# A change to a kernel

A Trainium2 kernel in raw Bass. Each change is traced through the code before it is run; then its result is given, and at the end why.

## The inputs

From the reference program:

~~~python
D_MODEL = 1024
BATCH = 1
SEQ = 256
DEPTH = 1
MEM_LEN = 256
MEM_HEADS = 4
MEM_HEAD_DIM = D_MODEL // MEM_HEADS
A_HEADS = 8
A_HEAD_DIM = 64
A_WIDTH = A_HEADS * A_HEAD_DIM
MOBA_BLOCK = 256
MOBA_TOPK = 3
B_HEADS = 4
B_QK_DIM = 64
B_V_DIM = 2 * B_QK_DIM
B_QK_WIDTH = B_HEADS * 2 * B_QK_DIM
B_WIDTH = B_HEADS * B_V_DIM
MIX_WIDTH = A_WIDTH + B_WIDTH
IN_WIDTH = 3 * A_WIDTH + 2 * B_QK_WIDTH + B_WIDTH
IN_SPLITS = [A_WIDTH, 2 * A_WIDTH, 3 * A_WIDTH, 3 * A_WIDTH + B_QK_WIDTH, 3 * A_WIDTH + 2 * B_QK_WIDTH]
N_ATT_HEADS = A_HEADS + B_HEADS
REL_BUCKETS = 32
REL_MAX_DIST = 128
D_FF = -(-8 * D_MODEL // (3 * 256)) * 256
Q_BLOCK = 128
EPS = 1e-6
NEG_INF = -1e30
DEPTH_2 = 2
N_A = DEPTH_2 // 2
N_B = DEPTH_2 - N_A
N_MEM = 256
HEAD_DIM = 64
RWKV_HEADS = 12
RWKV_DIM = RWKV_HEADS * HEAD_DIM
MEM_DIM = MEM_HEADS * HEAD_DIM
MIX_WIDTH_2 = RWKV_DIM + MEM_DIM
DECAY_LORA = 64
AAA_LORA = 64
MV_LORA = 32
GATE_LORA = 128
A_IN = RWKV_IN + MEM_DIM
MLA_HEADS = 12
def setup_inputs(seed=0):
    out = dict(first_inputs(seed))
    for name, value in second_inputs(seed + 1).items():
        if name != "x":
            out[name + "_2"] = value
    return out
def setup_inputs(seed=0):
    import zlib
    import numpy as np
    out = dict(_drawn_inputs(seed))
    spreads = {}
    factors = {'moba_out_g': 3.377,
     'diff_subln_g': 3.821,
     'cross_norm_g': 8.0,
     'mem_norm_g': 8.0,
     'ffn_norm_g': 3.448,
     'mem_norm_g_2': 8.0,
     'a_norm1_g_2': 2.951,
     'a_aaa_bias_2': 3.092,
     'a_lnx_g_2': 6.161,
     'a_lnx_b_2': 4.619,
     'a_norm2_g_2': 3.496,
     'kv_norm_g_2': 8.0,
     'kv_latent_g_2': 8.0,
     'b_norm1_g_2': 8.0,
     'b_q_norm_g_2': 8.0,
     'b_norm2_g_2': 4.796,
     'final_norm_g_2': 2.857}
    for name, (base, spread) in spreads.items():
        noise = np.random.default_rng([zlib.crc32(name.encode()), seed]).standard_normal(out[name].shape)
        drawn = base * np.exp(spread * noise) if base else spread * noise
        out[name] = __import__('jax').numpy.asarray(drawn.astype(out[name].dtype))
    for name, factor in factors.items():
        out[name] = (out[name] * factor).astype(out[name].dtype)
    return out
~~~

## The kernel

This version passes the check below. Parts that the changes do not touch are left out, as marked.

~~~python
import math
import numpy as np
import concourse.bass as bass
from concourse import mybir
F32 = mybir.dt.float32
F32R = mybir.dt.float32r
I32 = mybir.dt.int32
ACT = mybir.ActivationFunctionType
ALU = mybir.AluOpType
AX = mybir.AxisListType
P = 128
S = 256
NT = S // P
D = 1024
KT = D // P
FF = 2816
NPAIR = FF // 256
# ... lines 18 to 22 left out
RING = 4
UNIT = 2048
# ... lines 25 to 36 left out
class Signal:
    def __init__(self, nc, name, step=1, **stages):
        self.sem, self.step = nc.alloc_semaphore(name), step
        self.first, self.count, at = {}, stages, 0
        for stage, n in stages.items():
            self.first[stage] = at
            at += n
    def at(self, stage, n):
        assert 0 <= n < self.count[stage], (stage, n)
        return self.sem, self.step * (self.first[stage] + n + 1)
    def all(self, stage):
        return self.at(stage, self.count[stage] - 1)
# ... lines 49 to 51 left out
    def at(self, chain, n):
        return self.chains[chain].at("all", n)
# ... lines 54 to 59 left out
        self.engine, self.sem, self.n = engine, nc.alloc_semaphore(name), 0
# ... lines 61 to 101 left out
def schedule():
    units, of = [], {}
    for name, job in JOBS.items():
        of[name] = []
        if len(job) == 2:
# ... lines 107 to 111 left out
            for pair in range(NPAIR):
                for k0 in (0, 4):
                    of[name].append((len(units), k0, 4))
                    units.append(("pair", gate_up, pair, k0))
                if pair:
                    way_back(pair - 1)
            way_back(NPAIR - 1)
            continue
        w, nk, c0, width, _ = job
        pitch = 256 if (width <= 256 and nk == KT) else 512 if width <= 512 else width
        per = min(nk, UNIT // pitch)
        for k in (range(nk - per, -1, -per) if name[:4] == "aout" else range(0, nk, per)):
            n = min(per, nk - k)
            of[name].append((len(units), k, n))
            units.append(("part", w, k, n, c0, width, pitch))
    return units, of
SHIFTED = [b for pairs in AIN_PAIRS for pair in pairs for b in pair if b < SHB]
# ... lines 129 to 145 left out
TURNS = {"mix": FULL, "mem": FULL, "mixed": FULL, "mem2": FULL, "lat": [(0, 0, 2), (1, 0, 2)],
         "qlat": [(0, 0, 4), (1, 0, 4)], "bmix": [(0, 6, 2), (1, 6, 2)]}
SPLITS = {"cross": 1, "ffn0": 1, "n1": 1, "ffn1": 1, "kvb": 2, "ffn2": 1}
class Kernel:
# ... lines 150 to 155 left out
    def signals(self):
# ... lines 157 to 161 left out
        self.loaded = [nc.alloc_semaphore(f"weights_loaded_{s}") for s in range(RING)]
# ... lines 163 to 189 left out
        self.added = Signal(nc, "residual_added", **{n: KT // 2 for n in stages})
# ... lines 191 to 196 left out
        wide = dict(mix=1, ffn0=1, n1=2, ffn1=1, ffn2=1)
        self.diag = Signal(nc, "inverse_rms_diagonal", **wide)
# ... lines 199 to 217 left out
        self.blocks = Signal(nc, "channel_blocks_made", **{n: (0 if n in ("ff2", "ain4") else 3 if n[:2] == "ff" else 1)
                                                           for n in JOBS if n in RESIDUAL or n == "ff2" or n in BY_CHANNELS or n[:3] == "ain"})
        self.kept_v = Signal(nc, "heads_kept_by_dve", **{n: 2 if n[:2] == "in" else 1 for n in BY_CHANNELS})
        self.kept_a = Signal(nc, "heads_kept_by_act", **{n: 1 for n in BY_CHANNELS if n[:2] != "in"})
        self.mem_normed = Signal(nc, "memory_rows_normed", mem=2)
        self.raw_made = Signal(nc, "raw_channels", ain=11)
# ... lines 224 to 229 stand in the diff
        self.hid_hi = Signal(nc, "hidden_hi", **each)
        self.hid_lo = Signal(nc, "hidden_lo", **each)
        self.ht_turned = Signal(nc, "heads_turned", mk0=1, mk1=1, v=4, m1=1, l=12)
        self.ht_v = Signal(nc, "heads_by_dve", l=6)
# ... lines 234 to 249 left out
    def rw_signals(self):
# ... lines 251 to 253 left out
        self.pe_once = Signal(nc, "pe_products", mixcols=1, cols=1, up=12, squares=1, gate=3, norms=3, rk=3)
# ... lines 255 to 258 left out
        self.dve_once = Signal(nc, "dve_made", neg=1, mixcols=1, table=1, lam=3, masks=6, cols=3, scans=6, nrm=2,
# ... lines 260 to 293 left out
    def work(self, name, kb, shape, dtype=F32):
        size = 4 * int(np.prod(shape[1:]))
        assert kb * KB + size <= self.arena_size, (name, kb * KB + size, self.arena_size)
        return self.nc.alloc_sbuf_tensor_at(name, shape, dtype, offset=int(self.arena + kb * KB))
    def memory(self):
        nc = self.nc
        ring_at = nc.sbuf_base + (-nc.sbuf_base) % 64
        self.sb("ring_place", [P, RING * UNIT + 16])
        self.w_raw = nc.alloc_sbuf_tensor_at("w_raw", [P, RING, UNIT], F32, offset=ring_at)
        self.w_lo = nc.alloc_sbuf_tensor_at("w_lo", [P, RING, UNIT], F32R, offset=ring_at)
        self.w_hi = self.sb("w_hi", [P, RING, UNIT], F32R)
        self.x, self.xn = self.sb("x", [P, KT, S]), self.sb("xn", [P, NT, D])
        at = nc.sbuf_base + (-nc.sbuf_base) % 64
# ... lines 307 to 312 stand in the diff
        self.gains = [self.sb(f"gain_{b}", [P, RW]) for b in range(2)]
        self.gcols, self.gn1 = self.sb("gain_columns", [P, KT * len(CHANNEL_GAINS)]), self.sb("gain_columns_n1", [P, KT])
        self.R = self.sb("inverse_rms_rows", [P, 2, S])
        self.ones, self.mean_col = self.sb("ones", [P, P]), self.sb("mean_column", [P, 2])
        self.ch_ms, self.ch_rstd = self.sb("channel_mean_squares", [P, 8, 4]), self.sb("channel_inverse_rms", [P, 8, 4])
        self.ident, self.minus_half = self.sb("ident", [P, P]), self.sb("minus_half", [P, 16])
        self.cols = self.sb("cols", [P, 64])
# ... lines 320 to 334 left out
        work = self.work
# ... lines 336 to 339 left out
        self.bank = [nc.alloc_psum_tensor(f"bank{b}", [P, 512], F32)[:, :] for b in range(8)]
# ... lines 341 to 364 left out
        self.cross_kT = work("cross_kT", 8, [P, KT, S])
        self.cqT = work("cross_qT", 48, [P, KT, S])
        self.mem_kT = [work(f"mem_kT_{n}", 4 * n, [P, 2, S]) for n in range(2)]
        self.mem_v = [work(f"mem_v_{n}", 4 * n + 2, [P, NT, S]) for n in range(2)]
# ... lines 369 to 374 stand in the diff
        self.gate_up, self.head_of_t = work("gate_up", 83, [P, RW]), work("head_of_t", 87, [RW_HEADS, RW])
        self.raw = [g[:, 0:2 * S].rearrange("p (k t) -> p k t", k=2) for g in self.gains]
        self.sh, self.qmT = work("shifted", 48, [P, SHB, S]), work("memory_queries", 94, [P, 2, S])
        self.kk, self.lr = work("removal_key", 68, [P, RWB, S]), work("learning_rate", 74, [P, RWB, S])
# ... lines 379 to 423 left out
    def turn_target(self, stage):
        return {"mix": (self.XH, self.XL), "mem": (self.MH, self.ML), "mem2": (self.MH, self.ML), "lat": (self.LH, self.LL),
# ... lines 426 to 439 left out
    def split_target(self, stage, part):
        return (self.KH, self.KL) if (stage, part) == ("kvb", 0) else (self.XH, self.XL)
    def rstd_cols(self, stage):
        if stage in ROW_NORMS:
# ... lines 444 to 484 left out
        at, w = {"a": (0, 64), "b": (512, P), "c": (0, 256), "l": (0, 64)}.get(tag, (RW, 64))
# ... lines 486 to 503 left out
        which, pair, _ = LATENT_TURNS[n]
# ... lines 505 to 507 left out
    def col(self, name, b):
        return self.cols[:, COL_OF[name] + b:COL_OF[name] + b + 1]
# ... lines 510 to 517 left out
def recurrence_order():
# ... lines 519 to 527 left out
    beside = [[("rhs", 0), ("low", 0)], [("u", 0), ("low", 1)], [("state", 0), ("low", 2)], [("values", 1), ("rhs", 1), ("low", 3)],
              [("u", 1), ("low", 4)], [("before", 0), ("y", 0), ("low", 5)], [("state", 1), ("variance", 0), ("low", 6)],
              [("before", 1), ("y", 1), ("low", 7)], [("values", 2), ("rhs", 2)], [("variance", 1), ("low", 8)]]
    for level in range(1, LEVELS + 1):
        order += [("first", 2, level), ("first", 3, level)] + [(piece, n, 0) for piece, n in beside.pop(0)]
        order += [("second", 2, level), ("second", 3, level)] + [(piece, n, 0) for piece, n in beside.pop(0)]
    order += [(piece, n, 0) for piece, n in (
# ... lines 535 to 540 stand in the diff
    return key_side(c + 1)
def made_side(c, q):
    return removal_side(c + q)
def out_parts(c):
    return [(c, 0, RWB)] if c < NC - 1 else [(c, 4, RWB), (c + 1, 0, 4)]
def tensor_program(k):
    nc, PE, bank, ident = k.nc, k.nc.tensor, k.bank, k.ident[:, :]
    def matmul(out, lhs, rhs, start, stop):
        return nc.tensor.matmul(out, lhs, rhs, start=start, stop=stop)
# ... lines 550 to 552 left out
    def turns(stage, groups, *after):
        for sem, value in after:
            PE.wait_ge(sem, value)
        for n in groups:
            tok, k0, m = TURNS[stage][n]
            b = bank[k.turn_bank(stage, n)]
            for j in range(m):
                t = nc.tensor.transpose(b[:, j * P:(j + 1) * P], k.turn_source(stage, tok, k0 + j), ident)
            t.then_inc(k.turned.sem, 1)
    known = set()
    def turned_ready(stage, tok, kk, low):
        n = next(n for n, g in enumerate(TURNS[stage]) if g[0] == tok and g[1] <= kk < g[1] + g[2])
        if (stage, n, low) not in known:
            known.add((stage, n, low))
            PE.wait_ge(*(k.ch_lo if low else k.ch_hi).at(stage, n))
    def split_ready(stage, part, kk, low):
        if (stage, part, kk, low) not in known:
            known.add((stage, part, kk, low))
            PE.wait_ge(*(k.x_lo if low else k.x_hi).at(stage, KT * part + kk))
    PASSES = ((0, k.w_hi), (0, k.w_lo), (1, k.w_hi))
    def product(name, i, x, turned=None, split=None):
        u, k0, n = k.of[name][i]
        _, _, _, _, _, width, pitch = k.units[u]
        banks, first, final = JOBS[name][4], i == 0, i == len(k.of[name]) - 1
        s, segs = u % RING, [(c, min(512, width - c)) for c in range(0, width, 512)]
        PE.wait_ge(k.hi_done, u + 1)
        for tok in range(NT):
            for p_, (low, w) in enumerate(PASSES):
                if tok == 0 and p_ == 1:
                    PE.wait_ge(k.lo_done, u + 1)
                for kk in range(n):
                    if turned is not None:
                        turned_ready(turned, tok, k0 + kk, low)
                    if split is not None:
                        split_ready(split[0], split[1], k0 + kk, low)
                    for c, cw in segs:
                        m = matmul(bank[banks[tok * len(segs) + c // 512]][:, 0:cw], x[low][:, k0 + kk, tok * P:(tok + 1) * P],
                                   w[:, s, kk * pitch + c:kk * pitch + c + cw], first and p_ == 0 and kk == 0,
# ... lines 591 to 595 left out
        low, w = PASSES[p_]
# ... lines 597 to 620 left out
    def job(name, x, turned=None, split=None):
        for i in range(len(k.of[name])):
            product(name, i, x, turned, split)
    def channel_block(out, u, cols, k0, n, pitch, x, start, stop, turned=None, split=None):
        s = u % RING
        for p_, (low, w) in enumerate(PASSES):
            for kk in range(n):
                if turned is not None:
                    for tok in range(NT):
                        turned_ready(turned, tok, k0 + kk, low)
                if split is not None:
# ... lines 632 to 637 stand in the diff
        _, _, _, _, _, width, pitch = k.units[u]
        first, final, tiles = i == 0, i == len(k.of[name]) - 1, width // P
        PE.wait_ge(k.lo_done, u + 1)
        for m_ in range(tiles):
            m = channel_block(k.product_block(name, m_), u, m_ * P, k0, n, pitch, x, first and m_ % 2 == 0,
                              final and m_ % 2 == 1, turned, split)
# ... lines 644 to 649 left out
    def channel_job(name, x, turned=None, split=None):
        for i in range(len(k.of[name])):
            channel_product(name, i, x, turned, split)
    def mean_squares(stage):
        PE.wait_ge(*k.sums.all(stage))
        for j in range(2 if stage == "n1" else 1):
            for tok in range(NT):
                c = 2 * j + tok
                m = matmul(bank[7][:, c:c + 1], k.R[:, j, tok * P:(tok + 1) * P], k.mean_col[:, 0:1], True, True)
# ... lines 659 to 673 left out
    def heads_turned(stage, blocks, banks=(4, 5, 6, 7), freed=()):
# ... lines 675 to 736 left out
    X, M, L, Q = (k.XH, k.XL), (k.MH, k.ML), (k.LH, k.LL), (k.QH, k.QL)
# ... lines 738 to 743 left out
    first_products(X)
# ... lines 745 to 751 left out
    channel_product("in1", 0, X)
    PE.wait_ge(k.line_kept, 1)
    broadcast("mix")
    channel_product("in1", 1, X)
    beside = ["in2", "in3", "in4", "in5", "ck0", "ck1", "cv0", "cv1"]
    unit = one_unit(beside, {n: X if n[0] == "i" else M for n in beside}, "in0", {"ck0": "mem"})
    unit()
    kept("in1")
    def beside_a(i):
# ... lines 761 to 769 left out
        if i == 4:
            PE.wait_ge(*k.dve_once.at("cols", 1))
# ... lines 772 to 796 left out
    PE.wait_ge(*k.added.at("cross", 1))
    channel_product("cq0", 0, X, split=("cross", 0))
    channel_product("cq0", 1, X, split=("cross", 0))
    PE.wait_ge(*k.added.at("cross", 3))
    channel_product("cq1", 0, X)
    mean_squares("cross")
    channel_product("cq1", 1, X)
# ... lines 804 to 854 left out
    PE.wait_ge(*k.ht_a.all("mk1"))
    def feed_forward(n):
        name, stage = f"ff{n}", f"ffn{n}"
        def gates_and_values(pair, i):
            u, k0, nk = k.of[name][2 * pair + i]
# ... lines 860 to 868 stand in the diff
                        mean_squares(stage)
            m.then_inc(k.used, 1)
        def rows_back(pair):
            u, _, nk = k.of[name + "d"][pair]
# ... lines 873 to 879 left out
            for tok in range(NT):
                for half in range(2):
                    for p_, (low, w) in enumerate(PASSES):
                        if low and tok == half == 0:
                            PE.wait_ge(*k.hid_lo.at(name, pair))
                        for kk in range(nk):
                            m = matmul(bank[4 + 2 * tok + half][:, :], (k.HH, k.HL)[low][:, pair % 2, kk, tok * P:(tok + 1) * P],
                                       w[:, u % RING, kk * D + 512 * half:kk * D + 512 * half + 512], False,
                                       pair == NPAIR - 1 and p_ == 2 and kk == nk - 1)
                    if pair == NPAIR - 1:
                        m.then_inc(k.last_made.sem, 1)
            if pair < NPAIR - 1:
                m.then_inc(k.used, 1)
        def way_back(pair):
            u, _, nk = k.of[name + "d"][pair]
# ... lines 895 to 897 left out
            if pair == 0:
                PE.wait_ge(k.hi_done, u + 1)
                PE.wait_ge(*k.hid_hi.at(name, pair))
                for p_ in (0, 2, 1):
# ... lines 902 to 904 left out
                    for m_ in range(KT):
                        for kk in range(nk):
                            m = matmul(k.product_block(name, m_), w[:, u % RING, kk * D + m_ * P:kk * D + (m_ + 1) * P],
# ... lines 908 to 912 left out
            for m_ in range(KT):
                for p_, (low, w) in enumerate(PASSES):
                    if m_ == 0 and low:
                        PE.wait_ge(*k.hid_lo.at(name, pair))
                    for kk in range(nk):
                        m = matmul(k.product_block(name, m_), w[:, u % RING, kk * D + m_ * P:kk * D + (m_ + 1) * P],
                                   (k.HH, k.HL)[low][:, pair % 2, kk, :], False,
                                   pair == NPAIR - 1 and p_ == 2 and kk == nk - 1 and m_ % 2 == 1)
                if pair == NPAIR - 1 and m_ in (1, 3, 5):
# ... lines 922 to 928 stand in the diff
                    broadcast(stage)
            if pair == 1:
                PE.wait_ge(*k.r_kept.all(stage))
            if pair:
                way_back(pair - 1)
        way_back(NPAIR - 1)
    feed_forward(0)
    PE.wait_ge(*k.up_scaled.all("ff0"))
    def projection(g, i, between=None):
        if g >= 2 and i == 0:
            PE.wait_ge(*k.raw_made.at("ain", (1, 3, 4, 6)[g - 2]))
        channel_product(f"ain{g}", i, X, split=("n1", 0), between=between)
    def way_part(name, i, tiles, kks, start, final=False, ready=None):
        u, k0, _ = k.of[name][i]
        s, x = u % RING, k.OC["amix"]
        PE.wait_ge(k.lo_done, u + 1)
        for m_ in tiles:
            for p_, (low, w) in enumerate(PASSES):
                if ready is not None and m_ == 0 and p_ != 1:
                    PE.wait_ge(*(k.o_lo if low else k.o_hi).at("chunk", ready))
                for kk in kks:
                    m = matmul(k.product_block(name, m_), w[:, s, kk * 512 + m_ * P:kk * 512 + (m_ + 1) * P], x[low][:, k0 + kk, :],
# ... lines 951 to 964 left out
    PE.wait_ge(*k.up_scaled.all("ff1"))
    product("kvd", 0, (k.KH, k.KL), split=("kvb", 0))
    product("kvd", 1, (k.KH, k.KL), split=("kvb", 0))
    product("bin0", 0, X, split=("kvb", 1))
    mean_squares("kvb")
    product("bin0", 1, X, split=("kvb", 1))
    kept("kvd")
    job("bin1", X)
# ... lines 973 to 982 left out
        which, pair, b = LATENT_TURNS[n]
        for sem, value in freed:
# ... lines 985 to 1014 left out
    def way_out(kk, blocks, first=False, final=False):
        i, at = divmod(kk, 4)
# ... lines 1017 to 1021 left out
        for m_ in blocks:
            for p_, (low, w) in enumerate(PASSES):
                m = matmul(k.product_block("bout0", m_), w[:, u % RING, at * 512 + m_ * P:at * 512 + (m_ + 1) * P], x[low][:, kk, :],
# ... lines 1025 to 1083 left out
def recurrence_tensor(k, matmul, heads_turned, attention, way_part, projection):
    nc, PE, bank, ident = k.nc, k.nc.tensor, k.bank, k.ident[:, :]
# ... lines 1086 to 1159 left out
    for piece, n, level in recurrence_order():
# ... lines 1161 to 1169 left out
        elif piece == "second":
# ... lines 1171 to 1178 left out
        elif piece == "rows":
# ... lines 1180 to 1191 left out
        elif piece == "keys":
# ... lines 1193 to 1197 left out
        elif piece in ("values", "rhs"):
            rows = key_side(n)
            if piece == "values" or n == 0:
# ... lines 1201 to 1223 left out
        elif piece == "u":
# ... lines 1225 to 1235 left out
        elif piece == "state":
# ... lines 1237 to 1247 left out
        elif piece == "before":
            if n == 0:
                PE.wait_ge(*k.kb_a.all("chunk"))
            elif n == 1:
                PE.wait_ge(*k.ln_a.at("chunk", 0))
            elif n == 2:
# ... lines 1254 to 1262 left out
        elif piece == "y":
# ... lines 1264 to 1270 left out
        elif piece == "memory":
# ... lines 1272 to 1277 left out
        elif piece == "variance":
# ... lines 1279 to 1283 left out
        elif piece == "way":
# ... lines 1285 to 1292 left out
def vector_program(k):
    nc, V, bank = k.nc, k.nc.vector, k.bank
    split = {"n": 0, "end": k.of["aout0"][0][0]}
    def lo(n):
        while split["n"] < min(n, split["end"]):
            u = split["n"]
            s = u % RING
            V.wait_ge(k.hi_done, u + 1)
            V.tensor_tensor(k.w_lo[:, s, :], k.w_raw[:, s, :], k.w_hi[:, s, :].bitcast(F32), ALU.subtract).then_inc(k.lo_done, 1)
            split["n"] += 1
    def low_part(u, n):
        s, cols = u % RING, slice(n * UNIT // 4, (n + 1) * UNIT // 4)
        assert split["n"] == u
        V.wait_ge(k.hi_done, u + 1)
        low = V.tensor_tensor(k.w_lo[:, s, cols], k.w_raw[:, s, cols], k.w_hi[:, s, cols].bitcast(F32), ALU.subtract)
        if n < 3:
            k.dve.mark(low)
        else:
            low.then_inc(k.lo_done, 1)
            split["n"] += 1
# ... lines 1313 to 1319 left out
    def channels_lo(stage, turns):
        hi, low = k.turn_target(stage)
        for n in turns:
            tok, k0, m = TURNS[stage][n]
            cols = (slice(None), slice(k0, k0 + m), slice(tok * P, (tok + 1) * P))
            V.wait_ge(*k.ch_hi.at(stage, n))
            V.tensor_tensor(low[cols], k.turned_blocks(stage, n), hi[cols].bitcast(F32), ALU.subtract).then_inc(k.ch_lo.sem, 1)
    def gained(stage, n, rows):
        tok, k0, m = TURNS[stage][n]
        V.wait_ge(*k.turned.at(stage, n))
        V.tensor_tensor(rows[:, k0:k0 + m, tok * P:(tok + 1) * P],
                        bank[k.turn_bank(stage, n)][:, 0:m * P].rearrange("p (k t) -> p k t", k=m),
                        k.gain_cols(stage)[:, k0:k0 + m].unsqueeze(2).to_broadcast((P, m, P)), ALU.mult).then_inc(k.x_gained.sem, 1)
    def gained_lo(stage, n, rows):
        hi, low = k.turn_target(stage)
        tok, k0, m = TURNS[stage][n]
        cols = (slice(None), slice(k0, k0 + m), slice(tok * P, (tok + 1) * P))
        V.wait_ge(*k.ch_hi.at(stage, n))
        V.tensor_tensor(low[cols], rows[cols], hi[cols].bitcast(F32), ALU.subtract).then_inc(k.ch_lo.sem, 1)
# ... lines 1339 to 1362 left out
    def heads_kept(name):
        for n in range(2) if name[:2] == "in" else (1,):
            V.wait_ge(*((k.used, k.of[name][-1][0] + 1) if n else k.blocks.at(name, 0)))
            made = k.product_bank(name, n).rearrange("p (k t) -> p k t", k=2)
            if name[:2] == "in":
                V.wait_ge(*k.r_kept.all("mix"))
                heads, R = k.job_heads(name, n), k.R[:, 0:1, :].to_broadcast((P, 2, S))
                if int(name[2]) % 3 == 0:
                    heads, made, R = backwards(heads), by_tile(made), by_tile(R)
                V.tensor_tensor(heads, made, R, ALU.mult).then_inc(k.kept_v.sem, 1)
# ... lines 1373 to 1378 left out
        hi, low = k.split_target(stage, part)
        V.wait_ge(*k.x_hi.at(stage, KT * part + b))
        V.scalar_tensor_tensor(out=low[:, b, :], in0=k.x[:, b, :], scalar=k.split_gain(stage, part, b), in1=hi[:, b, :].bitcast(F32),
                               op0=ALU.mult, op1=ALU.subtract).then_inc(k.x_lo.sem, 1)
    def add(name, made, n, b, ending):
        V.wait_ge(*((k.used, ending + 1) if n == made - 1 else k.blocks.at(name, n)))
        V.tensor_tensor(k.x[:, b:b + 2, :], k.product_bank(name, n).rearrange("p (k t) -> p k t", k=2), k.x[:, b:b + 2, :],
                        ALU.add).then_inc(k.added.sem, 1)
    def residual(name, b0=0):
        stage = RESIDUAL[name]
        made, ending = (4, k.of[name + "d"][-1][0]) if len(JOBS[name]) == 2 else (2, k.of[name][-1][0])
        for n in range(made):
            add(name, made, n, b0 + 2 * n, ending)
# ... lines 1392 to 1400 left out
    def sum_blocks(stage, j=0):
        sq = k.sq[stage + "_2" * j]
        V.wait_ge(*k.ch_squares.at(stage, 9 if j else 1))
        k.dve.mark(V.tensor_tensor(sq[:, 0:4, :], sq[:, 0:4, :], sq[:, 4:8, :], ALU.add))
        V.wait_ge(*k.dve.so_far())
        k.dve.mark(V.tensor_tensor(sq[:, 0:2, :], sq[:, 0:2, :], sq[:, 2:4, :], ALU.add))
        V.wait_ge(*k.dve.so_far())
        V.tensor_tensor(k.R[:, j, :], sq[:, 0, :], sq[:, 1, :], ALU.add).then_inc(k.sums.sem, 1)
# ... lines 1409 to 1412 left out
    def heads_copied(stage, n, dst, rows=P):
        V.wait_ge(*k.ht_turned.at(stage, n))
        V.tensor_copy(dst, bank[k.heads_bank(stage, n)][0:rows, :].rearrange("p (k t) -> p k t", k=2)).then_inc(k.ht_v.sem, 1)
    def attention(tag, between=None, finish=None):
# ... lines 1417 to 1420 left out
        def inverse(i):
# ... lines 1422 to 1434 left out
            for tok in range(NT):
# ... lines 1436 to 1439 left out
                r = V.scalar_tensor_tensor(out=E[:, a:z], in0=E[:, a:z], scalar=stat(h)[:, 4 + tok:5 + tok], in1=E1[:, a:z],
                                           op0=ALU.mult, op1=ALU.add)
# ... lines 1442 to 1444 left out
        def maxima(heads):
            for h in heads:
# ... lines 1447 to 1450 left out
                if bias:
# ... lines 1452 to 1457 left out
                    for tok in range(NT):
                        cols = slice(off[tok], off[tok] + spans[tok])
                        r = V.tensor_tensor_reduce(out=k.lbuf[:, h % 2, cols], in0=b[:, cols], in1=k.head_bias(tag, h)[:, cols],
                                                   scale=-scale, scalar=HUGE, op0=ALU.add, op1=ALU.min,
# ... lines 1462 to 1466 left out
                for tok in range(NT):
                    r = V.tensor_reduce(out=stat(h)[:, tok:tok + 1], in_=b[:, off[tok]:off[tok] + spans[tok]], axis=AX.X,
# ... lines 1469 to 1509 left out
    V.tensor_tensor(k.w_lo[:, 0, 0:1024], k.w_raw[:, 0, 0:1024], k.w_hi[:, 0, 0:1024].bitcast(F32), ALU.subtract).then_inc(k.first_lo, 1)
    V.wait_ge(k.hi_done, 1)
    V.tensor_tensor(k.w_lo[:, 0, 1024:UNIT], k.w_raw[:, 0, 1024:UNIT], k.w_hi[:, 0, 1024:UNIT].bitcast(F32),
                    ALU.subtract).then_inc(k.lo_done, 1)
    split["n"] = 1
# ... lines 1515 to 1529 left out
    V.tensor_reduce(out=k.lamb[:, 0:2], in_=k.lprod[:, :, :], axis=AX.X, op=ALU.add).then_inc(k.dve_once.sem, 1)
# ... lines 1531 to 1533 left out
    V.tensor_scalar(k.lamb[:, 5:6], k.lamb[:, 4:5], -LAMBDA_INIT, None, ALU.add).then_inc(k.dve_once.sem, 1)
# ... lines 1535 to 1537 left out
    def beside_a(i):
        if i == 4:
# ... lines 1540 to 1543 left out
            V.wait_ge(*k.pe_once.at("cols", 0))
            n = KT * len(CHANNEL_GAINS)
            V.tensor_copy(k.cols[:, 0:ROWS_LOADED], bank[3][:, 0:ROWS_LOADED]).then_inc(k.dve_once.sem, 1)
            V.tensor_copy(k.gcols[:, KT:n], bank[3][:, P + KT:P + n]).then_inc(k.dve_once.sem, 1)
            V.wait_ge(*k.dve_once.at("cols", 1))
# ... lines 1549 to 1596 left out
    def cross_maxima(h):
        stat = k.stats[:, h, :]
        V.wait_ge(*k.qk.at("c", h))
        for tok in range(NT):
            k.dve.mark(V.tensor_reduce(out=stat[:, tok:tok + 1], in_=bank[4 + h % 2][:, tok * S:(tok + 1) * S], axis=AX.X, op=ALU.max,
# ... lines 1602 to 1605 left out
    def cross_exps_normed(h):
# ... lines 1607 to 1610 left out
        for tok in range(NT):
            cols = slice(tok * S, (tok + 1) * S)
            r = V.tensor_scalar(E[:, cols], E[:, cols], stat[:, 4 + tok:5 + tok], None, ALU.mult)
# ... lines 1614 to 1617 left out
        high, low = k.OC["oc"]
# ... lines 1619 to 1637 left out
    residual_job("co1", 4)
    sum_blocks("ffn0")
    def feed_forward(n):
        name, stage = f"ff{n}", f"ffn{n}"
# ... lines 1642 to 1647 stand in the diff
            lo(u + 1 + AHEAD)
            if pair == 0:
                mean_squares(stage)
            V.wait_ge(*k.gate_made.at(name, pair))
            if pair == 0:
# ... lines 1653 to 1661 stand in the diff
            V.wait_ge(*k.up_scaled.at(name, pair))
            V.tensor_tensor(k.values[:, par, :, :], k.gates[:, par, :, :], k.values[:, par, :, :], ALU.mult).then_inc(k.hidden.sem, 1)
            V.wait_ge(*k.hid_hi.at(name, pair))
            V.tensor_tensor(k.HL[:, par, :, :], k.values[:, par, :, :], k.HH[:, par, :, :].bitcast(F32),
                            ALU.subtract).then_inc(k.hid_lo.sem, 1)
# ... lines 1667 to 1678 left out
    recurrence_vector(k, attention, product, low_part, split)
    for b in range(KT):
        V.scalar_tensor_tensor(out=k.x[:, b, :], in0=k.x[:, b, :], scalar=k.gain_cols("final", b), in1=k.R[:, 0, :], op0=ALU.mult,
# ... lines 1682 to 1690 left out
    k.dve.mark(V.tensor_scalar(around, angle, 1.0 / (2 * math.pi), magic, ALU.mult, ALU.add))
# ... lines 1692 to 1694 left out
    for part in (6.28125, 0.0019350051879882812, 2 * math.pi - 6.28125 - 0.0019350051879882812):
        V.wait_ge(*k.dve.so_far())
        k.dve.mark(V.scalar_tensor_tensor(out=red, in0=around, scalar=-part, in1=src, op0=ALU.mult, op1=ALU.add))
# ... lines 1698 to 1702 left out
    V.tensor_scalar(rope[:, 3, :, :], rope[:, 3, :, :], -1.0, math.pi / 2, ALU.mult, ALU.add).then_inc(k.dve_once.sem, 1)
# ... lines 1704 to 1726 left out
    def rotate(src, heads, stage, part=0):
        for tok in range(NT):
# ... lines 1729 to 1737 left out
            V.tensor_tensor(t2, k.tmp[:, 2, 0:heads, :], k.tmp[:, 3, 0:heads, :], ALU.add).then_inc(k.dve_once.sem, 1)
# ... lines 1739 to 1764 left out
    def latent_attention():
        _, _, spans, off, total, _ = k.attention("l")
        high, low = k.OC["bmix"]
        def stat(j):
            return k.stats[:, j % 4, :]
        for i in range(MLA_HEADS + 4):
            if i < MLA_HEADS:
# ... lines 1772 to 1776 left out
                for tok in range(NT):
                    cols = slice(off[tok], off[tok] + spans[tok])
                    r = V.tensor_tensor_reduce(out=k.lbuf[:, i % 2, cols], in0=bank[4 + i % 2][:, cols], in1=k.causal[:, cols],
                                               scale=-k.scale_of("l"), scalar=HUGE, op0=ALU.add, op1=ALU.min,
# ... lines 1781 to 1784 left out
            if 1 <= i <= MLA_HEADS:
# ... lines 1786 to 1790 left out
                for tok in range(NT):
                    cols = slice(off[tok], off[tok] + spans[tok])
                    r = V.tensor_scalar(E[:, cols], E[:, cols], stat(j)[:, 4 + tok:5 + tok], None, ALU.mult)
# ... lines 1794 to 1809 left out
    def output_gained(n):
        tok, cols = n // 2, slice(n % 2 * 512, n % 2 * 512 + 512)
# ... lines 1812 to 1814 left out
        V.tensor_tensor(k.xn[:, tok, cols], bank[4 + n][:, :], k.last_gain[:, cols], ALU.mult).then_inc(k.last_gained.sem, 1)
# ... lines 1816 to 1826 left out
def raw_of(g, n):
    return sum(len(pairs) for pairs in AIN_PAIRS[:g]) + n
# ... lines 1829 to 1831 left out
def recurrence_vector(k, attention, product, low_part, split):
    nc, V, bank, sh = k.nc, k.nc.vector, k.bank, k.sh
    rB, kB = sh[:, 0:RWB, :], sh[:, RWB:2 * RWB, :]
    kk, lr, cs, ar = k.kk, k.lr, k.cs, k.ar
    R = k.R[:, 1:2, :].to_broadcast((P, 2, S))
    def raw_pair(g, n):
# ... lines 1838 to 1840 left out
        if b >= SHB:
            V.tensor_tensor(k.qmT[:, :, :], made, R, ALU.mult).then_inc(k.raw_made.sem, 1)
            return
        at = SHIFTED.index(b)
        if at >= 4:
            V.wait_ge(*k.shifted.at("sh", at - 3))
        V.tensor_tensor(k.raw[at // 2 % 2], made, R, ALU.mult).then_inc(k.raw_made.sem, 1)
    def shift_pair(g, n):
        for b in AIN_PAIRS[g][n]:
# ... lines 1850 to 1852 left out
            V.scalar_tensor_tensor(out=sh[:, b, 1:S], in0=k.raw[at // 2 % 2][:, at % 2, 0:S - 1], scalar=k.col("a_shift_mu_2", b),
                                   in1=sh[:, b, 1:S], op0=ALU.mult, op1=ALU.add).then_inc(k.shifted.sem, 1)
    def columns(name):
        return k.cols[:, COL_OF[name]:COL_OF[name] + RWB]
# ... lines 1857 to 1871 left out
    for b in range(RWB):
        V.wait_ge(*k.act_once.at("ups", 2 * b))
        V.tensor_tensor_scan(out=cs[:, b, :, :].rearrange("p c t -> p (c t)"), data0=k.reset[:, :, :].rearrange("p c t -> p (c t)"),
                             data1=k.sig[:, b, :, :].rearrange("p c t -> p (c t)"), initial=0.0, op0=ALU.mult,
                             op1=ALU.add).then_inc(k.dve_once.sem, 1)
# ... lines 1877 to 1887 left out
        V.scalar_tensor_tensor(out=kk[:, b, :], in0=kB[:, b, :], scalar=k.col("a_k_k_2", b),
                               in1=bank[4 + b // 2][:, b % 2 * S:(b % 2 + 1) * S], op0=ALU.mult, op1=ALU.mult).then_inc(k.dve_once.sem, 1)
# ... lines 1890 to 1906 left out
    pairs = k.bk[:, :, :, :].rearrange("p b (m e) z -> p (b m) (e z)", e=2)
    def additions(half):
        return pairs[:, 6 * half:6 * half + 6, C:3 * C].rearrange("p n (e t) -> p n e t", e=2)
    def keys(half, e):
        return pairs[:, 6 * half:6 * half + 6, 3 * C * e:3 * C * e + C]
# ... lines 1912 to 1915 left out
        k.dve.mark(V.scalar_tensor_tensor(out=removals(half), in0=of_chunks(kk, half), scalar=-1.0, in1=decays(k.down, half, 0),
                                          op0=ALU.mult, op1=ALU.mult))
# ... lines 1918 to 1942 left out
    split["end"] = k.total_units
# ... lines 1944 to 1950 left out
    def first_inverse(n):
# ... lines 1952 to 1960 left out
        V.tensor_tensor(k.xt[:, m, h0:h0 + 6, :], k.xt[:, m, h0:h0 + 6, :], k.unit[:, :].unsqueeze(1).to_broadcast((P, 6, C)),
                        ALU.add).then_inc(k.xt0.sem, 1)
# ... lines 1963 to 1976 left out
    for piece, n, level in recurrence_order():
        if piece == "batch":
            first_inverse(n)
        elif piece == "first":
# ... lines 1981 to 1984 left out
        elif piece == "second":
# ... lines 1986 to 1988 left out
            V.tensor_tensor(xt, bank[2 * q + 1][:, 0:6 * C].rearrange("p (h t) -> p h t", h=6), xt, ALU.add).then_inc(k.xt_v.of(f"q{q}"), 1)
# ... lines 1990 to 1992 left out
            elif n < 2:
                V.wait_ge(*k.xt0.at("batch", n + 2))
                turn(n + 2)
        elif piece == "rest" and n == 0:
            V.wait_ge(*k.act_once.all("rk"))
            V.tensor_tensor(rest[:, :, :], rest[:, :, :], sh[:, 2 * RWB:3 * RWB, :], ALU.mult).then_inc(k.dve_once.sem, 1)
        elif piece == "rest":
            V.wait_ge(*k.act_once.all("gate"))
            V.wait_ge(*k.dve_once.at("rest", 0))
            for b in range(RWB):
                r = V.scalar_tensor_tensor(out=rest[:, b, :], in0=rest[:, b, :], scalar=k.col("a_lnx_b_2", b),
                                           in1=k.gate[:, b // 2, b % 2, :], op0=ALU.add, op1=ALU.mult)
# ... lines 2005 to 2007 left out
        elif piece == "state":
# ... lines 2009 to 2011 left out
        elif piece == "low":
            low_part(k.of["aout0"][0][0] + n // 4, n % 4)
        elif piece in ("rhs", "u") and n >= 2:
            kept_by_dve(k, piece, n)
        elif piece == "memory":
# ... lines 2017 to 2019 left out
        elif piece == "y":
# ... lines 2021 to 2024 left out
        elif piece == "scale":
# ... lines 2026 to 2029 left out
            for part, b0, b1 in out_parts(n):
# ... lines 2031 to 2034 left out
                V.tensor_tensor(ys, ys, rest[:, b0:b1, tokens], ALU.add).then_inc(k.o_v.sem, 1)
        elif piece == "lows":
# ... lines 2037 to 2042 left out
    V, made = k.nc.vector, k.bank[5][made_side(n, 1), 0:RWB * C].rearrange("p (b v) -> p b v", b=RWB)
# ... lines 2044 to 2051 left out
def scalar_program(k):
    nc, A, bank = k.nc, k.nc.scalar, k.bank
    split = {"n": 0, "end": k.of["aout0"][0][0]}
    def hi(n):
        while split["n"] < min(n, split["end"]):
            u = split["n"]
            s = u % RING
            A.wait_ge(k.loaded[s], 16 * (u // RING + 1))
            if u >= RING:
                A.wait_ge(k.used, u - RING + 1)
            A.activation(k.w_hi[:, s, :], k.w_raw[:, s, :], ACT.Copy).then_inc(k.hi_done, 1)
            split["n"] += 1
    def high_part(u, n):
        s, cols = u % RING, slice(n * UNIT // 4, (n + 1) * UNIT // 4)
        assert split["n"] == u
        A.wait_ge(k.loaded[s], 16 * (u // RING + 1))
        A.wait_ge(k.used, u - RING + 1)
# ... lines 2069 to 2074 left out
    def squares(stage, rows, width, junk=None):
# ... lines 2076 to 2078 left out
    def channels_hi(stage, turns):
        high, _ = k.turn_target(stage)
        for n in turns:
            tok, k0, m = TURNS[stage][n]
# ... lines 2083 to 2085 left out
    def gained_hi(stage, gained, groups=(0, 1, 2, 3)):
        high, _ = k.turn_target(stage)
        for n in groups:
            tok, k0, m = TURNS[stage][n]
            cols = (slice(None), slice(k0, k0 + m), slice(tok * P, (tok + 1) * P))
            A.wait_ge(*k.x_gained.at(stage, n))
            A.activation(high[cols], gained[cols], ACT.Copy).then_inc(k.ch_hi.sem, 1)
# ... lines 2093 to 2112 left out
        elif name not in BY_CHANNELS:
# ... lines 2114 to 2121 left out
    def residual(name, b0=0):
        stage = RESIDUAL[name]
        for b in range(b0, KT if len(JOBS[name]) == 2 else b0 + 4):
            A.wait_ge(*k.added.at(stage, b // 2))
# ... lines 2126 to 2132 left out
    def broadcast(stage):
        n = 2 if stage == "n1" else 1
        A.wait_ge(*k.r_made.all(stage))
        A.activation(k.R[:, 0:n, :], bank[7][:, 0:n * S].rearrange("p (k t) -> p k t", k=n), ACT.Copy).then_inc(k.r_kept.sem, 1)
    def heads_copied(stage, n, dst, rows=P):
        A.wait_ge(*k.ht_turned.at(stage, n))
        A.activation(dst, bank[k.heads_bank(stage, n)][0:rows, :].rearrange("p (k t) -> p k t", k=2), ACT.Copy).then_inc(k.ht_a.sem, 1)
    def attention(tag, between=None, finish=None):
        n, step, spans, off, total, dv = k.attention(tag)
        bias = ATTENTIONS[tag][2]
        def exponentials(heads):
            for h in heads:
                L = k.lbuf[:, h % 2, 0:total] if bias else bank[4 + h % 2][:, 0:total]
# ... lines 2146 to 2198 left out
    A.activation(k.w_hi[:, 0, 0:1024], k.w_raw[:, 0, 0:1024], ACT.Copy).then_inc(k.first_hi, 1)
    A.wait_ge(k.loaded[0], 16)
    A.activation(k.w_hi[:, 0, 1024:UNIT], k.w_raw[:, 0, 1024:UNIT], ACT.Copy).then_inc(k.hi_done, 1)
# ... lines 2202 to 2207 left out
    for n, (tok, k0, m) in enumerate(TURNS["mix"]):
# ... lines 2209 to 2221 left out
        for tile, (at, n) in enumerate(((P, P), (0, S))):
# ... lines 2223 to 2281 left out
    def cross_exps(h):
# ... lines 2283 to 2286 left out
        for tok in range(NT):
            cols = slice(tok * S, (tok + 1) * S)
# ... lines 2289 to 2297 left out
        at = (h % 2) * 512
# ... lines 2299 to 2323 left out
    def feed_forward(n):
        name, stage = f"ff{n}", f"ffn{n}"
        for pair in range(NPAIR):
            par, u = pair % 2, k.of[name][2 * pair][0]
# ... lines 2328 to 2331 left out
            A.wait_ge(*k.gate_scaled.at(name, pair))
            A.activation(k.gates[:, par, :, :], k.gates[:, par, :, :], ACT.Silu).then_inc(k.silu.sem, 1)
# ... lines 2334 to 2336 left out
            A.activation(k.HH[:, par, :, :], k.values[:, par, :, :], ACT.Copy).then_inc(k.hid_hi.sem, 1)
# ... lines 2338 to 2410 left out
    def latent_attention():
        _, _, spans, off, total, _ = k.attention("l")
        for i in range(MLA_HEADS + 3):
            if i < MLA_HEADS:
# ... lines 2415 to 2417 left out
                for tok in range(NT):
                    cols = slice(off[tok], off[tok] + spans[tok])
# ... lines 2420 to 2461 left out
    A, bank, sh = k.nc.scalar, k.bank, k.sh
# ... lines 2463 to 2577 left out
def gpsimd_program(k):
# ... lines 2579 to 2581 left out
    def power(stage, n, ms, eps, factor=None):
# ... lines 2583 to 2607 left out
        if stage in ("ffn0", "ffn1", "ffn2"):
# ... lines 2609 to 2646 left out
    G.tensor_tensor(k.centring[:, :], k.centring[:, :], k.ident[:, :], ALU.add).then_inc(k.pool_once.sem, 1)
# ... lines 2648 to 2666 left out
    G.wait_ge(*k.dve_once.at("cols", 0))
    G.tensor_scalar(k.omm[:, :], k.cols[:, COL_OF["a_shift_mu_2"]:COL_OF["a_shift_mu_2"] + SHB], -1.0, 1.0, ALU.mult,
                    ALU.add).then_inc(k.pool_once.sem, 1)
    G.tensor_scalar(k.omk[:, :], k.cols[:, COL_OF["a_k_a_2"]:COL_OF["a_k_a_2"] + RWB], -1.0, 1.0, ALU.mult,
                    ALU.add).then_inc(k.pool_once.sem, 1)
# ... lines 2672 to 2718 left out
def sync_program(k):
# ... lines 2720 to 2723 left out
    for u in range(1, k.total_units):
        if u >= RING:
            SP.wait_ge(k.used, u - RING + 1)
        nc.sync.dma_start(k.w_raw[:, u % RING, :], k.t["weights"][u]).then_inc(k.loaded[u % RING], 16)
    for tok in range(NT):
        for half, rows in enumerate((k.last_rows_v, k.last_rows_a)):
            cols = slice(512 * half, 512 * half + 512)
            SP.wait_ge(*rows.at("last", tok))
            nc.sync.dma_start(k.out_dram[tok * P:(tok + 1) * P, cols], k.xn[:, tok, cols]).then_inc(k.io_out, 16)
# ... lines 2733 to 2773 left out
def place_unit(unit, spec, arrays):
    if spec[0] == "pair":
        _, names, pair, k0 = spec
# ... lines 2777 to 2784 left out
    _, name, k0, nk, c0, width, pitch = spec
# ... lines 2786 to 2816 left out
~~~

## The check

Each version is built for the chip and then run in the instruction-level simulator with its race detector on. The run must end, and the outputs must be finite and agree with the reference within bounds. A version can fail by a data race, a semaphore race, a deadlock, NaN or inf, wrong values, a read of memory that it has not written, or a refusal by the build. The simulator fills memory that was never written with NaN and refuses most reads of bytes that still belong to an earlier tile.

## Change 1, to the kernel above

~~~diff
--- before.py
+++ after.py
@@ -224,6 +224,8 @@
         each = {f"ff{n}": NPAIR for n in range(3)}
         self.gate_made = Signal(nc, "gates_made", **each)
         self.gate_scaled = Signal(nc, "gates_scaled", **each)
+        wide = {f"ff{n}": 2 * (NPAIR - NARROW) for n in range(3)}
+        self.wide_read = [Signal(nc, "gates_banks_read", **wide), Signal(nc, "values_banks_read", **wide)]
         self.up_scaled = Signal(nc, "values_scaled", **each)
         self.silu = Signal(nc, "silu", **each)
         self.hidden = Signal(nc, "hidden", **each)
@@ -307,6 +309,7 @@
         self.sb("channels_place", [P, 2 * KT * S + 16])
         self.XH = nc.alloc_sbuf_tensor_at("x_channels_hi", [P, KT, S], F32R, offset=at)
         self.XL = nc.alloc_sbuf_tensor_at("x_channels_lo", [P, KT, S], F32R, offset=at + 4 * KT * S)
+        self.XB = nc.alloc_sbuf_tensor_at("x_channels_both", [P, 2, KT, S], F32R, offset=at)
         self.XG = nc.alloc_sbuf_tensor_at("x_channels_gained", [P, KT, S], F32, offset=at + 4 * KT * S)
         def in_channels(name, kb, shape):
             return nc.alloc_sbuf_tensor_at(name, shape, F32, offset=int(at + kb * KB))
@@ -369,6 +372,7 @@
         self.mk_rows = [work(f"mem_k_rows_{n}", 64 + 2 * n, [P, NT, S]) for n in range(2)]
         self.HH = work("hidden_hi", 46, [P, 2, 2, S], F32R)
         self.HL = work("hidden_lo", 50, [P, 2, 2, S], F32R)
+        self.wide = [work("gates_wide", 16, [P, 2, 2, S]), work("values_wide", 20, [P, 2, 2, S])]
         self.gates, self.values = work("gates", 54, [P, 2, 2, S]), work("values", 58, [P, 2, 2, S])
         self.last_gain, self.last_sq = work("output_gain", 8, [P, D]), work("output_squares", 24, [P, 512])
         self.decay_up, self.aaa_up = work("decay_up", 80, [64, RW]), work("aaa_up", 80, [P, RW])
@@ -535,6 +539,7 @@
         ("u", 2), ("memory", 0), ("low", 9), ("state", 2), ("scale", 0), ("values", 3), ("rhs", 3), ("lows", 0), ("low", 10), ("before", 2),
         ("scale", 1), ("u", 3), ("lows", 1), ("low", 11), ("low", 12), ("low", 13), ("y", 2), ("before", 3), ("low", 14), ("low", 15), ("y", 3), ("variance", 2), ("way", 0), ("variance", 3), ("way", 1), ("scale", 2), ("scale", 3), ("lows", 2), ("lows", 3))]
     return order
+NARROW = 2
 def key_side(c):
     return slice(C * (c % 2), C * (c % 2) + C)
 def removal_side(c):
@@ -632,6 +637,14 @@
                     split_ready(split[0], split[1], k0 + kk, low)
                 m = matmul(out, w[:, s, kk * pitch + cols:kk * pitch + cols + P], x[low][:, k0 + kk, :],
                            start and p_ == 0 and kk == 0, stop and p_ == 2 and kk == n - 1)
+        return m
+    def wide_block(b, u, cols, k0, n, pitch, start, stop):
+        s, halves = u % RING, bank[b][:, :].rearrange("p (h t) -> p h t", h=2)
+        for kk in range(n):
+            matmul(halves, k.w_hi[:, s, kk * pitch + cols:kk * pitch + cols + P], k.XB[:, :, k0 + kk, :], start and kk == 0, False)
+        for kk in range(n):
+            m = matmul(bank[b][:, 0:S], k.w_lo[:, s, kk * pitch + cols:kk * pitch + cols + P], k.XH[:, k0 + kk, :], False,
+                       stop and kk == n - 1)
         return m
     def channel_product(name, i, x, turned=None, split=None, between=None):
         u, k0, n = k.of[name][i]
@@ -860,9 +873,14 @@
             par = pair % 2
             PE.wait_ge(k.lo_done, u + 1)
             for j in range(2):
+                if pair > NARROW and i == 0:
+                    PE.wait_ge(*k.wide_read[j].at(name, 2 * (pair - 1 - NARROW) + 1))
                 for c in range(2):
-                    m = channel_block(bank[2 * par + j][:, c * S:(c + 1) * S], u, 256 * j + P * c, k0, nk, 512, X,
-                                      i == 0 and c == 0, i == c == 1, split=(stage, 0))
+                    if pair >= NARROW:
+                        m = wide_block(2 * j + c, u, 256 * j + P * c, k0, nk, 512, i == 0, i == 1)
+                    else:
+                        m = channel_block(bank[2 * par + j][:, c * S:(c + 1) * S], u, 256 * j + P * c, k0, nk, 512, X,
+                                          i == 0 and c == 0, i == c == 1, split=(stage, 0))
                 if i == 1 and j == 0:
                     m.then_inc(k.gate_made.sem, 1)
                     if pair == 0:
@@ -922,7 +940,10 @@
                     m.then_inc(k.blocks.sem, 1)
             m.then_inc(k.used, 1)
         for pair in range(NPAIR):
-            PE.wait_ge(*(k.added.at(stage, 2 * pair + 1) if pair < 2 else k.up_scaled.at(name, pair - 2)))
+            if pair < NARROW:
+                PE.wait_ge(*k.added.at(stage, 2 * pair + 1))
+            elif pair == NARROW:
+                PE.wait_ge(*k.up_scaled.at(name, pair - 1))
             for i in range(2):
                 gates_and_values(pair, i)
                 if (pair, i) == (1, 0):
@@ -1642,6 +1663,14 @@
         R = k.R[:, 0:1, :].to_broadcast((P, 2, S))
         def pairs(b):
             return bank[b][:, :].rearrange("p (k t) -> p k t", k=2)
+        def scaled(pair, j, out, sem):
+            if pair < NARROW:
+                V.tensor_tensor(out, pairs(2 * pair + j), R, ALU.mult).then_inc(sem, 1)
+                return
+            for c in range(2):
+                V.tensor_tensor(k.wide[j][:, c, :, :], pairs(2 * j + c), R, ALU.mult).then_inc(k.wide_read[j].sem, 1)
+            V.wait_ge(*k.wide_read[j].at(name, 2 * (pair - NARROW) + 1))
+            V.tensor_tensor(out, k.wide[j][:, :, 0, :], k.wide[j][:, :, 1, :], ALU.add).then_inc(sem, 1)
         for pair in range(NPAIR):
             par, u = pair % 2, k.of[name][2 * pair][0]
             lo(u + AHEAD)
@@ -1653,9 +1682,9 @@
                 V.wait_ge(*k.r_kept.all(stage))
             else:
                 V.wait_ge(*k.hid_lo.at(name, pair - 1))
-            V.tensor_tensor(k.gates[:, par, :, :], pairs(2 * par), R, ALU.mult).then_inc(k.gate_scaled.sem, 1)
+            scaled(pair, 0, k.gates[:, par, :, :], k.gate_scaled.sem)
             V.wait_ge(k.used, u + 2)
-            V.tensor_tensor(k.values[:, par, :, :], pairs(2 * par + 1), R, ALU.mult).then_inc(k.up_scaled.sem, 1)
+            scaled(pair, 1, k.values[:, par, :, :], k.up_scaled.sem)
             if pair:
                 lo(u + 2 + AHEAD)
             V.wait_ge(*k.silu.at(name, pair))
~~~

### Trace

**Step 1. The hunks.**
- `signals`: `wide_read`, two Signals with 2·(11−2)=18 counts per feed-forward; the local name `wide` is rebound.
- `memory`: `XB` [P,2,KT,S] F32R at `at`, over `XH` and `XL`.
- `memory`: `self.wide`, two buffers at arena 16 and 20 KB.
- `NARROW = 2`.
- `wide_block`: three products per k in a bank split in two halves.
- `gates_and_values`: wait on `wide_read`; banks `2*j+c` from pair 2.
- The pair loop on PE: waits at pairs 0, 1 and 2 only.
- `scaled` in the vector program, and its two call sites.

**Step 2. The alias XB.** `XH` occupies 4·8·256 = 8192 bytes at `at`, and `XL` starts at `at + 4*KT*S`, also 8192. In `XB` the second dimension steps KT·S = 2048 elements = 8192 bytes, so `XB[:, 0]` is XH and `XB[:, 1]` is XL. The place holds 2·KT·S floats plus padding, so XB fits. Who writes those bytes before pair 2? Pairs 0 and 1 go through `channel_block` with `split=(stage, 0)`, whose `split_ready` waits for every `x_hi` and `x_lo` of k 0 to 7. MATMULs stay in program order, so the wide reads come behind those waits. `XG` shares XL's bytes, but the narrow passes already read XL in this same stage.

**Step 3. Operands and arithmetic of wide_block.** The moving operand is [P,2,256], 512 columns, which is the limit; the output is 512 fp32, one 2 KiB bank. The partition dimension is first and the later dimensions stay in the row. Half 0 receives w_hi·x_hi, half 1 w_hi·x_lo, and then `bank[b][:, 0:S]` adds w_lo·x_hi. These are the three PASSES. The slices of `w_hi` and `w_lo` keep pitch 512 and column 256j+128c.

**Step 4. Flags.** `start` is true at i=0, kk=0, over the full bank: the Trainium skill's PSUM page says the first flag clears the bits of the whole bank and overwrites. Every later product adds. Can half 1 be read although its own products never carry `stop`? The closing product on half 0 carries it for that bank at i=1. The narrow form was likewise closed only by c=1 while its c=0 half had none, and on the chip `last_mm` has no effect. The value is right.

**Step 5. Change from narrow to wide banks.** Pair 0 fills banks 0,1 and pair 1 fills 2,3. `scaled` reads `pairs(2 * pair + j)`, matching `2*par+j` for those pairs. Pair 2 writes 0,1,2,3 and waits `up_scaled.at(name, 1)`. The vector queue is in order, and its four reads of pairs 0 and 1 precede that increment. In particular, `gate_scaled` of pair 1 was followed by a wait for `used`, and pair 0 was closed through `silu` and `up_scaled` waits. All four banks are free.

**Step 6. Steady pairs.** Pair 3, i=0: j=0 waits index 2·0+1=1 of `wide_read[0]`, meaning both gate banks of pair 2 were read; j=1 waits the same of `wide_read[1]`. Pair 6 waits index 7. Pair 10 waits index 15. The vector side at pair 10 asks index 17 of 18. Assertions hold. At i=1 no new wait is needed, since the reads of the current pair start only after `gate_made` for banks 0,1 and after `used >= u+2` for banks 2,3. While vector reads 0,1, PE writes 2,3: different banks, no collision. `gate_made` sits on the last matmul of c=1 at j=0, after both gate banks.

**Step 7. Is there a cycle?** PE at pair 2 waits for `up_scaled(1)`. Vector needs `gate_made(1)`, its own `hid_lo(0)`, `r_kept`, and both units of pair 1 used; PE has issued all of these, the broadcast at (1,0) included. `way_back(0)` was issued before pair 2 too. PE at pair 3 waits for reads of pair 2, which need pair 2's products and vector's end of pair 1 (`hid_hi(1)`), none of which needs pair 3. The weights: with `AHEAD` 3, `lo(u+1+AHEAD)` touches unit u+3, needing `used >= u`, already met when pair 2 runs. `AHEAD` itself and ACT's `hi` calls are left out; no printed line makes them need a pair 3 unit.

**Step 8. scaled on the vector engine.** Each `ALU.mult` has one PSUM input and one SBUF input. `k.wide[j][:, c, :, :]` is [P, half, S]. The sum takes `[:, :, 0, :]` plus `[:, :, 1, :]`, each [P, c, S], into `gates[:, par]` [P,2,S]. R is repeated in both halves, so scaling before adding is equal. The read after write on the same engine is covered by the wait on `wide_read` at 2·(pair−2)+1. Is the next pair's overwrite ordered after this sum's read? For gates, vector waits `silu`, behind ACT's wait on `gate_scaled`; for values it waits `up_scaled` itself.

**Step 9. After the last pair.** Pair 10 now leaves all four banks read by vector. PE waits `up_scaled.all` after ff0 and ff1. In ff2 the last way back waits `hid_lo(10)`, which vector issues after those reads. The next stage's XH and XL come after `added`, behind the last way back, behind all gate products.

**Step 10. Place of the wide buffers.** Each is 4·2·2·256 = 4096 bytes: 16–20 and 20–24 KB. Printed neighbours: `cross_kT` 8–16, memory keys and values 0–8, `last_gain` 8–12, `last_sq` from 24, HH 46–50, HL 50–54, gates 54–58, values 58–62. None overlaps. Other arena tensors are in lines left out, so a table kept through a feed-forward at 16–24 KB cannot be excluded, nor is one shown.

**Step 11. Names.** The earlier dict `wide` serves `diag`; the rebinding comes later, and none of the printed Signals after `wide_read` uses `wide`. Unprinted lines 234 to 249 are not known to use it. Two more semaphores are taken; the total cannot be formed.

**Step 12. Weighing.** No printed line yields a fault. The riskiest new access is PE's rewrite of banks 0 to 3 each pair, closed by `PE.wait_ge(*k.wide_read[j].at(name, 2 * (pair - 1 - NARROW) + 1))` and at pair 2 by `up_scaled.at(name, pair - 1)`. What remains open is the arena range 16–24 KB. The forecast is a pass.

Verdict before the run: it passes the check (chance of passing: 77 in 100).

### Result

The version read memory that it had not written, or went out of bounds.

~~~text
RuntimeError: Attempt to read data for sbuf tensor x_channels_both_53 (id: 15) accessed memory that's potentially conflicting with
  - x_channels_hi_51 (line 310, 
~~~

## Trying a fix

The message, cut after `line 310,`, refuses a read through `x_channels_both_53` because the bytes conflict with `x_channels_hi_51`; 310 is that tensor's allocation, `self.XH = ...`. Step 2 proved the addresses and the waits right, but not the ownership. The hi parts are written through `XH` and the low parts through `XL`, while nothing writes through `XB`. The first `wide_block`, at pair 2, reads `k.XB[:, :, k0 + kk, :]`, a third allocation over bytes that belong to the other two. The added `alloc_sbuf_tensor_at("x_channels_both", ...)` set it off. Writers and readers must share one tensor. Making `XH` and `XL` views of `XB` supplies this for every stage at once; changing each writer would touch many places. `self.wide` is written and read through the same tensors and has no such slip.

~~~diff
--- before.py
+++ after.py
@@ -308,7 +308,6 @@
         at = nc.sbuf_base + (-nc.sbuf_base) % 64
         self.sb("channels_place", [P, 2 * KT * S + 16])
-        self.XH = nc.alloc_sbuf_tensor_at("x_channels_hi", [P, KT, S], F32R, offset=at)
-        self.XL = nc.alloc_sbuf_tensor_at("x_channels_lo", [P, KT, S], F32R, offset=at + 4 * KT * S)
         self.XB = nc.alloc_sbuf_tensor_at("x_channels_both", [P, 2, KT, S], F32R, offset=at)
+        self.XH, self.XL = self.XB[:, 0, :, :], self.XB[:, 1, :, :]
         self.XG = nc.alloc_sbuf_tensor_at("x_channels_gained", [P, KT, S], F32, offset=at + 4 * KT * S)
         def in_channels(name, kb, shape):
~~~

Both halves are now written and read through one tensor, at the same addresses, so the refusal goes. `XG` still overlays the low half, but `w_raw` and `w_lo` already alternate over parts of one ring, so ownership by parts works. The views are sliced as `bank` and `raw` are. Risks are a left-out line that needs a tensor handle, and a hidden conflict of `self.wide` at 16 to 24 KB. A pass is the likelier end. Chance of passing: 80 in 100.

The patched version passed the check.

The run confirms that shared ownership through `XB` answers the refusal and that the wide buffers pass at their place; the patched version was not run on a chip. Addresses and instructions stay the same, so the patch only quiets the check and gives up nothing. That the hi parts are written through `XH` in the feed-forward stages rests on left-out lines; the printed low write goes through `split_target`. No other printed place needs mending.

## Why change 1 failed

The rule comes from the check as stated: the simulator refuses most reads of bytes that still belong to an earlier tile, and an equal address does not pass them to a new name. Before the change each half was read by the name it was written under. On a chip the Trainium skill's SBUF page describes an operand as one start address with step and count pairs, and the `split_ready` waits of pairs 0 and 1 come first on the same engine, so the checker alone objects.

The trace in hindsight. Step 2 went wrong. It asked "Who writes those bytes before pair 2?" and closed the question with address arithmetic and `split_ready`. The printed code showed the conflict: XH and XL were separate allocations, `split_target` returns `(self.XH, self.XL)`, and no printed line writes XB. Asking who writes under the name XB gives nobody.

Step 2's remark that `XG` shares XL's bytes concerns reads through XL, a name that is itself written, not a read through a name never written. `w_raw` and `w_lo` share an offset in the same way, and each is written under its own name.

Step 7 stated `AHEAD` as 3, but no printed line gives its value. The waits and operands of Steps 3, 5, 6 and 8 are left unchanged by the patched version, which passed. It also keeps the wide buffers where Step 10 left a doubt, so the check found no conflict there. Step 12 was wrong to say that no printed line yields a fault: the allocation of XB and its read in `wide_block` carry it.

To carry over. When a change lays a new named tensor over existing ones to read them in one access pattern, check that the bytes were written under that same name; correct addresses and waits do not satisfy this checker, while views of one allocation do.
